# A change to a kernel

A Trainium2 kernel in raw Bass. Each change is traced through the code before it is run; then its result is given, and at the end why.

## The inputs

From the reference program:

~~~python
D_MODEL = 1024
BATCH = 1
SEQ = 512
DEPTH = 1
DEC_BATCH = 8
DEC_SEQ = 1
PAST_LEN = 1024
PAGE_SIZE = 128
D_RNN = D_MODEL
LRU_BLOCKS = 16
LRU_BW = D_RNN // LRU_BLOCKS
CONV_W = 4
LRU_C = 8.0
N_HEADS = 8
HEAD_DIM = 64
N_KV = 2
GROUP = N_HEADS // N_KV
D_Q = N_HEADS * HEAD_DIM
D_KV = N_KV * HEAD_DIM
ROPE_DIM = HEAD_DIM // 4
ROPE_THETA = 500000.0
CMP_LEN = 32
CMP_STRIDE = 16
CMP_HID = 256
SLC_BLOCK = 64
N_SEL = 16
WINDOW = 512
Q_BLOCK = 64
N_EXPERTS = 32
TOP_K = 4
D_FF = D_MODEL
SWIGLU_LIMIT = 7.0
SWIGLU_ALPHA = 1.702
EPS = 1e-6
NEG = -1e30
BIG = 1e30
kernel_name = 'hawk_nsa_moe_step'
~~~

The reference program's inputs, by name, type and shape:

~~~text
x_prompt: float32 [1, 512, 1024]
x_sample: float32 [8, 1, 1024]
page_table: int32 [8, 8]
cache_k_cmp: float32 [1, 80, 128, 2, 64]
cache_v_cmp: float32 [1, 80, 128, 2, 64]
cache_k_slc: float32 [1, 80, 128, 2, 64]
cache_v_slc: float32 [1, 80, 128, 2, 64]
cache_k_win: float32 [1, 8, 512, 2, 64]
cache_v_win: float32 [1, 8, 512, 2, 64]
state_h: float32 [1, 8, 1024]
state_conv: float32 [1, 8, 3, 1024]
g_mix: float32 [1, 1024]
w_in: float32 [1, 1024, 5400]
conv_w: float32 [1, 4, 1024]
conv_b: float32 [1, 1024]
lru_wa: float32 [1, 16, 64, 64]
lru_ba: float32 [1, 16, 64]
lru_wx: float32 [1, 16, 64, 64]
lru_bx: float32 [1, 16, 64]
lru_lambda: float32 [1, 1024]
g_q: float32 [1, 64]
g_k_cmp: float32 [1, 64]
g_k_slc: float32 [1, 64]
g_k_win: float32 [1, 64]
cmp_pos_k: float32 [1, 32, 64]
cmp_w1_k: float32 [1, 32, 64, 256]
cmp_w2_k: float32 [1, 256, 64]
cmp_pos_v: float32 [1, 32, 64]
cmp_w1_v: float32 [1, 32, 64, 256]
cmp_w2_v: float32 [1, 256, 64]
w_proj_a: float32 [1, 1024, 1024]
w_proj_b: float32 [1, 512, 1024]
w_out: float32 [1, 1024, 1024]
g_ffn: float32 [1, 1024]
router_w: float32 [1, 1024, 32]
router_b: float32 [1, 32]
exp_w_up: float32 [1, 32, 1024, 2048]
exp_b_up: float32 [1, 32, 2048]
exp_w_down: float32 [1, 32, 1024, 1024]
exp_b_down: float32 [1, 32, 1024]
~~~

## The kernel

This version passes the check below. Parts that the changes do not touch are left out, as marked.

~~~python
from contextlib import ExitStack
import math
import numpy as np
import concourse.bass as bass
from concourse import mybir
ALU = mybir.AluOpType
ACT = mybir.ActivationFunctionType
AX = mybir.AxisListType.X
F32 = mybir.dt.float32
I32 = mybir.dt.int32
U32 = mybir.dt.uint32
F32R = mybir.dt.float32r
P = 128
D = 1024
KD = D // P
NPR = 512
NSA = 8
NT = NPR + NSA
# ... lines 19 to 25 left out
HD = 64
NKV = 2
NG = 4
# ... lines 29 to 33 left out
TC = QC + KVC + 3 * NH
LP = 8
NCH = 32
CHS = PAST // 16
CF = 256
WIN = 512
NE = 32
TOPK = 4
RT = 5
# ... lines 43 to 48 left out
LIMIT = 7.0
ALPHA = 1.702
SLOT = 4096
NSLOT = 6
# ... lines 53 to 71 left out
def build(nc, d):
    ctx = ExitStack()
    with ctx:
        def sb(name, shape, dt=F32):
            return ctx.enter_context(nc.sbuf_tensor(name, shape, dt))
        def sem(name):
            return ctx.enter_context(nc.semaphore(name))
        def both(name, cols):
            with nc.sbuf_tensor(name, [P, cols], F32) as plain:
                pass
            return plain, ctx.enter_context(nc.sbuf_tensor(name + "_rounded", [P, cols], F32R))
        ring, ring_r = both("ring", NSLOT * SLOT)
        slab, slab_r = both("slab", KD * TC)
        xn_st, xn_r = both("xn", KD * NT)
        xn = xn_st[:, :].rearrange("p (k t) -> p k t", k=KD)
# ... lines 87 to 95 stand in the diff
        small = sb("small", [P, SMALL])
        bank = ctx.enter_context(nc.psum_tensor("bank", [P, 8, 512], F32))
# ... lines 98 to 108 left out
        causal = part(P)
# ... lines 110 to 142 left out
        NFRONT = j
        eslot = [(NFRONT + c) % NSLOT for c in range(6)]
        ebase = [16 * loads[s] for s in eslot]
# ... lines 146 to 156 left out
        Y = slab[:, 12 * NT:20 * NT].rearrange("p (m t) -> p m t", m=KD)
# ... lines 158 to 180 left out
        OA = [x.rearrange("p (g v e) -> p g v e", g=NG, v=NKV) for x in (qf[:, 576:1088], slab[:, 5120:5632])]
        sw2 = slab[:, 0:1024]
        sw2o = slab[:, 1024:1088]
# ... lines 184 to 190 stand in the diff
        tT = kvf[:, 0:KD * P].rearrange("p (k t) -> p k t", k=KD)
        xr = kvf[:, 1024:1024 + 2048].rearrange("p (b n) -> p b n", b=2)
        lg = kvf[:, 3072:3072 + RT * NE].rearrange("p (t e) -> p t e", t=RT)
        gd = [kvf[:, 3360:3360 + NE], kvf[:, 3520:3520 + NE]]
# ... lines 195 to 201 stand in the diff
        tokid = rcon[:, 200:200 + RT].bitcast(I32)
        m4 = qtf[:, 520:520 + RT * NE].rearrange("p (t e) -> p t e", t=RT)
        mx8 = qtf[:, 680:680 + RT * 8].rearrange("p (t k) -> p t k", t=RT)
        ix8 = qtf[:, 720:720 + RT * 8].rearrange("p (t k) -> p t k", t=RT)
        ixf = qtf[:, 760:760 + RT * 4].rearrange("p (t k) -> p t k", t=RT)
        gate = qtf[:, 780:780 + RT * 4].rearrange("p (t k) -> p t k", t=RT)
        rs = qtf[:, 800:832]
        posn = qtf[:, 832:832 + RT * NE].rearrange("p (t e) -> p t e", t=RT)
# ... lines 210 to 229 stand in the diff
            act_steps dve_steps pool_steps small_in ident_in page_in gains_in bd_in
            x_squared x_summed x_root xn_ready tok_done tok_copied ss_ready rs_root qk_ready qk_turned qk_dve qk_act
            kv_out ar_done ar_copied ag_done ag_gelu r_done i_done th_ready ti_ready xc_ready decay_ready gap_ready
            gap_root y_ready lam_ready lam_exp gates_t
# ... lines 234 to 244 stand in the diff
        x_in, wtok_in = ([sem(f"{n}{c}") for c in range(4)] for n in ("x_in", "wtok_in"))
        ring_in = [sem(f"ring_in{i}") for i in range(NSLOT)]
        block = ctx.enter_context(nc.Block())
        items = []
        for qt in range(QT_N):
            items.append(("cmp", qt, 0, 0))
            full = [("full", qt, b, g) for b in (1, 2) for g in range(NG)]
# ... lines 252 to 254 left out
        n_cmp = [sum(x[0] == "cmp" for x in items[:i + 1]) for i in range(len(items))]
        n_v = [a + b for a, b in zip(n_full, n_cmp)]
# ... lines 257 to 266 stand in the diff
            return P if k < QT_N else NSA
        frees = {"ar0": (S["ar_done"], 4), "ag0": (S["ag_done"], 4), "ar1": (S["ar_done"], 8), "ag1": (S["ag_done"], 8),
                 "xsk": (S["cs_done"], 4), "w1k": (S["cp_done"], 2), "xsv": (S["cs_done"], 8), "w1v": (S["cp_done"], 4),
                 "kslc": (S["smp_pe"], 2), "vslc": (S["smp_pe"], 9), "kwin": (S["smp_pe"], 3), "vwin": (S["smp_pe"], 7),
# ... lines 271 to 274 left out
        before = {}
# ... lines 276 to 282 left out
        def some_pages(eng, dst, pool, signal, first, n):
            with eng.Fori(first // 4, (first + n) // 4) as i:
                rows = [eng.value_load(pagetab[0:1, bass.ds(4 * i + u, 1)].bitcast(I32), min_val=0, max_val=d["n_phys"] - 1)
                        for u in range(4)]
                for u, page in enumerate(rows):
                    eng.dma_start(dst[:, bass.ds((4 * i + u) * P, P)], pool[bass.ds(page * P, P), :]).then_inc(signal, 16)
        @block.sync
        def _(sp):
            for c in range(4):
                sp.dma_start(xn[:, 2 * c:2 * c + 2, :], d["xT"][:, 2 * c:2 * c + 2, :]).then_inc(x_in[c], 16)
            for c in range(4):
                sp.dma_start(wtok[:, 2 * c:2 * c + 2, :], d["w_tok"][:, 2 * c:2 * c + 2, :]).then_inc(wtok_in[c], 16)
            def slots_free(name):
                for other in dict.fromkeys(before[name]):
                    sp.wait_ge(*frees[other])
            def load(name, src):
                slots_free(name)
                sp.dma_start(chunk(name)[:, 0:src.shape[1]], src).then_inc(ring_in[slot_of[name]], 16)
# ... lines 301 to 307 left out
            sp.wait_ge(S["page_in"], 16)
            sp.wait_ge(S["xn_ready"], KD)
# ... lines 310 to 316 left out
            sp.dma_start(chunk("kwin").rearrange("p (n k) -> p n k", n=NSA), d["k_win"])\
                .then_inc(ring_in[slot_of["kwin"]], 16)
            slots_free("vwin")
            for n in range(NSA):
                sp.dma_start(chunk("vwin")[:, n * WIN:(n + 1) * WIN].rearrange("p (t c) -> p t c", t=4),
                             d["v_win"][n].rearrange("(t p) c -> p t c", p=P)).then_inc(S["vwin_in"], 16)
            for c in range(2):
                load(f"ga{c}", d["w_ch"][4 + c])
                load(f"gb{c}", d["w_ch"][6 + c])
                load(f"pa{c}", d["w_pa"][c])
# ... lines 327 to 349 stand in the diff
            with sp.If(most > P):
# ... lines 351 to 357 stand in the diff
            mm = pe.matmul
            def two_halves(pair, lhsT, rhs, first, last):
                for h in (0, 1):
                    r = mm(bank[:, 2 * pair + h, 0:HN], lhsT, rhs[:, h * HN:(h + 1) * HN], start=first, stop=last)
# ... lines 362 to 407 left out
            for m in range(KD):
                for name, pair, done, freed in (("ar", 0, "ar_done", "ar_copied"), ("ag", 1, "ag_done", "ag_gelu")):
                    name += str(m // 4)
                    if m % 4 == 0:
                        pe.wait_ge(ring_in[slot_of[name]], count_of[name])
# ... lines 413 to 618 left out
            for m in range(KD):
                c = slice((m % 4) * P, (m % 4 + 1) * P)
                for x, (name, done, ks) in enumerate((("ga", "ga_done", KD), ("pa", "pa_done", KD),
# ... lines 622 to 635 left out
                    src = {"pa": Y, "pb": oT}.get(name[:2], xn)
# ... lines 637 to 665 left out
            def turn_tile(t):
                pe.wait_ge(S["t_ready"], t + 1)
                if t >= 2:
                    pe.wait_ge(S["y0_ready"], t - 1)
# ... lines 670 to 680 left out
            def turn_gates(t):
# ... lines 682 to 685 left out
                pe.transpose(bank[0:NE, 5, 0:RN], gd[t % 2][0:RN, :], ident[0:RN, 0:RN]).then_inc(S["gd_turned"], 1)
            def down_biases(t):
                pe.wait_ge(S["gd_copied"], t + 1)
                if t == RT - 1:
                    pe.wait_ge(S["y0_ready"], t)
                for h in range(2):
                    r = mm(bank[0:RN, 2 + h, :], gdT[0:NE, 0:RN], bdn[:, h * 512:(h + 1) * 512], start=True, stop=True)
                r.then_inc(S["bd_done"], 1)
            pe.wait_ge(S["m_ready"], KD)
            for t in range(RT + 2):
# ... lines 696 to 710 left out
                    turn_gates(t - 2)
                if t >= 2:
# ... lines 713 to 754 stand in the diff
            block_of(NE - 2, 0, True)
            block_of(NE - 1, 1, False)
            pe.wait_ge(S["ovf_ready"], 1)
            most = pe.value_load(ovf[0:1, 1:2].bitcast(I32), min_val=0, max_val=NT)
            with pe.If(most > P):
                with pe.Fori(0, NE) as e:
                    for b in range(4):
                        turn_rows(4 * e + (NE + b), b % 2)
                        block_of(4 * e + (NE + b), b % 2, False)
        @block.scalar
        def _(act):
# ... lines 766 to 768 left out
            for k in range(KD):
                if k % 2 == 0:
                    act.wait_ge(x_in[k // 2], 16)
                fn(xsq[:, k, :], xn[:, k, :], ACT.Square).then_inc(S["x_squared"], 1)
            act.wait_ge(S["x_summed"], 1)
            act.wait_ge(S["lam_ready"], 1)
            fn(split(rstd), halves(3), ACT.Sqrt, scale=1.0 / D, bias=eps1[:, 0:1]).then_inc(S["x_root"], 1)
            fn(lt[:, 1, :], lt[:, 0, :], ACT.Exp, scale=-1.0).then_inc(S["lam_exp"], 1)
# ... lines 777 to 781 left out
            for t in range(TT):
# ... lines 783 to 787 left out
                fn(kvraw[0:m, t, 512:792], bank[0:m, b + 2, 0:280], ACT.Copy).then_inc(S["tok_copied"], 1)
                act.wait_ge(S["ss_ready"], t + 1)
                fn(rsq[0:m, t, :], ssq[0:m, t, :], ACT.Sqrt, scale=1.0 / HD, bias=eps1[0:m, 0:1]).then_inc(S["rs_root"], 1)
                if t >= 1:
                    turned_queries(t - 1)
            def gates_of(m):
# ... lines 794 to 797 left out
                fn(split(A[:, j, :]), halves(2), ACT.Tanh, scale=0.5, bias=hb[:, 0, m:m + 1]).then_inc(S["th_ready"], 1)
                act.wait_ge(S["i_done"], m + 1)
                fn(split(IX[:, j, :]), halves(3), ACT.Tanh, scale=0.5, bias=hb[:, 1, m:m + 1]).then_inc(S["ti_ready"], 1)
# ... lines 801 to 880 left out
            def turned(i):
# ... lines 882 to 889 left out
                if kind == "cmp":
                    fn(PT[:, i % 2, 0, 0:256], bank[:, 4, 0:256], ACT.Copy).then_inc(S["att_ta"], 1)
                else:
                    n = (qt + 1) * P
                    fn(PT[:, i % 2, :, 0:n], bank[:, 4:6, 0:n], ACT.Copy).then_inc(S["att_ta"], 1)
            act.wait_ge(S["ck_done"], 2)
            fn(ckT[:, :], bank[:, 0, :], ACT.Copy)
            fn(cv[:, :, :], bank[:, 2, :].rearrange("p (t c) -> p t c", t=4), ACT.Copy).then_inc(S["ck_act"], 1)
            act.wait_ge(S["ck_copied"], 2 * NG)
            exponentials(0)
            R = slice(0, NROW)
            for i in range(len(items)):
                if i == len(items) - 1:
                    act.wait_ge(S["smp_max"], 1)
                    fn(sw[R, 0:512], sw[R, 0:512], ACT.Exp, scale=SCALE, bias=stat[R, 8:9], accum_out=stat[R, 9:10])\
                        .then_inc(S["smp_act"], 1)
# ... lines 906 to 908 left out
            for b in (2, 1):
                act.wait_ge(S["smp_max"], 4 - b)
                fn(stat[R, 12:13], stat[R, 11:12], ACT.Exp, scale=SCALE, bias=stat[R, 8:9])
                if b == 1:
                    src, out = sw[R, :], sw[R, :]
                else:
                    src, out = bank[R, 5, 1:WIN], sw[R, 1:WIN]
                fn(out, src, ACT.Exp, scale=SCALE, bias=stat[R, 8:9], accum_out=stat[R, 9:10]).then_inc(S["smp_act"], 1)
            for m in range(KD):
                for x, done in ((0, "ga_done"), (1, "gb_done")):
# ... lines 919 to 921 left out
                    fn(split(sg[:, x, :]), halves(2 * x), ACT.Tanh, scale=0.5).then_inc(S["sg_ready"], 1)
            def turned_gates(t):
                act.wait_ge(S["gd_turned"], t + 1)
                if t >= 1:
                    act.wait_ge(S["bd_done"], t)
                fn(gdT[0:NE, 0:RN], bank[0:NE, 5, 0:RN], ACT.Copy).then_inc(S["gd_copied"], 1)
            for t in range(RT + 2):
# ... lines 929 to 936 left out
                if t < RT:
                    act.wait_ge(S["xm_ready"], t + 1)
                    fn(sq_rows[0:RN, :], xm[0:RN, t % 3, :], ACT.Square, accum_out=stat[0:RN, 0:1]).then_inc(S["ss2"], 1)
                    act.wait_ge(S["ss2"], t + 1)
                    fn(stat[0:RN, 1:2], stat[0:RN, 0:1], ACT.Sqrt, scale=1.0 / D, bias=eps1[0:RN, 0:1]).then_inc(S["rstd2"], 1)
                if 1 <= t <= RT:
                    act.wait_ge(S["ex_in"], t)
                    x = ixf[0:RN, t - 1, :]
# ... lines 945 to 975 stand in the diff
            block_of(NE - 2, 0, True)
            block_of(NE - 1, 1, False)
            act.wait_ge(S["ovf_ready"], 1)
            most = act.value_load(ovf[0:1, 1:2].bitcast(I32), min_val=0, max_val=NT)
# ... lines 980 to 986 stand in the diff
            v = nc.vector
# ... lines 988 to 995 left out
            v.tensor_scalar(negc[:, :, :], cmask[:, :, :], 1.0, -NEG, ALU.subtract, ALU.mult).then_inc(S["lam_ready"], 1)
# ... lines 997 to 1098 left out
            def prompt_rows(vv):
                src = kT[:, 0, 0:NPR] if vv == 0 else bank[:, 7, :]
                src = src.rearrange("p (c l two) -> p two l c", c=NCH, l=LP)
# ... lines 1102 to 1129 left out
            for f in range(2):
                for h in range(2):
                    src = ghp[:, 1, f, h * 32:(h + 1) * 32].rearrange("p (o c) -> p o c", o=1).to_broadcast([P, 4, 32])
# ... lines 1133 to 1247 left out
            one(v.tensor_scalar(stat[R, 8:9], stat[R, 10:11], -SCALE, None, ALU.mult), S["smp_max"])
# ... lines 1249 to 1251 left out
            one(v.tensor_reduce(sw[R, 512:576], sw[R, 0:512].rearrange("p (n c) -> p c n", n=NSA), AX, ALU.add), S["smp_dve"])
            def branch_max(b):
# ... lines 1254 to 1264 left out
                if b:
                    dve.wait_ge(S["smp_pe"], 4)
                    one(v.memset(sw[R, 0:1], 0.0))
                one(v.tensor_scalar(stat[R, 8:9], stat[R, 10:11], -SCALE, None, ALU.mult), S["smp_max"])
            def branch_turned(b, tiles):
                dve.wait_ge(S["smp_act"], 3 - b)
# ... lines 1271 to 1275 left out
                dve.wait_ge(S["smp_pe"], 8 - 2 * b)
                one(v.tensor_copy(pt[:, 0:tiles * NROW], bank[:, 6, 0:tiles * NROW]), S["smp_dve"])
            def branch_out(b):
                dve.wait_ge(S["smp_pe"], 9 - 2 * b)
# ... lines 1280 to 1284 left out
                one(v.scalar_tensor_tensor(oS[R, :], sw2o[R, :], stat[R, 17 + b:18 + b], oS[R, :], ALU.mult, ALU.add), S["smp_dve"])
            branch_max(1)
            dve.wait_ge(S["smp_pe"], 4)
            pt = PT[:, 0, 0:2, :].rearrange("p a k -> p (a k)")
            one(v.tensor_copy(pt[:, 0:256], bank[:, 6, 0:256]), S["smp_dve"])
# ... lines 1290 to 1293 left out
            dve.wait_ge(S["smp_pe"], 5)
# ... lines 1295 to 1309 left out
            dve.wait_ge(S["smp_pe"], 10)
            for kv in range(NKV):
                one(v.tensor_copy(oT[kv * HD:(kv + 1) * HD, :, NPR:NT],
                                  bank[0:HD, 7, 0:NROW].rearrange("p (n g v) -> p v g n", n=NSA, g=NG)[:, kv, :, :]),
                    S["smp_dve"] if kv else None)
            for m in range(KD):
# ... lines 1316 to 1318 left out
                dve.wait_ge(S["sg_ready"], 2 * m + 2)
                dve.wait_ge(S["pb_done"], m + 1)
# ... lines 1321 to 1326 stand in the diff
                if t >= 3:
# ... lines 1328 to 1372 left out
            def first_rows(t):
                dve.wait_ge(S["bd_done"], t + 1)
                x = xm[N, t % 3, :].rearrange("p (h n) -> p h n", h=2)
                one(v.tensor_tensor(x, x, bank[N, 2:4, :], ALU.add), S["y0_ready"])
            for t in range(RT + 2):
# ... lines 1378 to 1385 left out
                if t == RT:
                    places(RT - 1)
                    one(v.tensor_reduce(ovf[N, 0:1], bank[N, 5, P + NE:P + 2 * NE], AX, ALU.max))
# ... lines 1389 to 1438 stand in the diff
            dma(ident[:, :], d["ident"]).then_inc(S["ident_in"], 16)
            dma(pagetab[0:1, :].bitcast(I32), d["pages"]).then_inc(S["page_in"], 16)
            dma(gain.rearrange("p h c -> p (h c)"), d["gains"]).then_inc(S["gains_in"], 16)
            pool.wait_ge(S["qk_ready"], TT)
            dma(oT_st[:, 0:2 * KD * P], d["blockw"]).then_inc(S["bd_in"], 16)
            for t in range(TT):
                m = fraction(t)
                dma(d["o_kv"][t * P:t * P + m, :], kvraw[0:m, t, 0:KVC]).then_inc(S["kv_out"], 16)
            dma(d["o_vwin"][:, WIN - 1, :], kvraw[0:NSA, QT_N, VC + 2 * P:VC + 3 * P]).then_inc(S["kv_out"], 16)
            dma(table, d["table0"]).then_inc(S["table_in"], 16)
            dma(trow[NT:NT + P, :], d["zeros"]).then_inc(S["table_in"], 16)
            dma(d["y"][NT:NT + P, :], d["zeros"]).then_inc(S["table_in"], 16)
            dma(d["o_kwin"][:, :, 0:WIN - 1], d["k_win"][:, :, 1:WIN]).then_inc(S["outs_done"], 16)
            dma(d["o_vwin"][:, 0:WIN - 1, :], d["v_win"][:, 1:WIN, :]).then_inc(S["outs_done"], 16)
            pool.wait_ge(S["qk_dve"], TT)
            dma(d["o_kwin"][:, :, WIN - 1], kT[:, 2, NPR:NT], allow_slow_non_contiguous=True).then_inc(S["outs_done"], 16)
# ... lines 1455 to 1459 left out
            dma(w2.rearrange("p v f c -> p (v f c)"), d["w2"]).then_inc(S["w2_in"], 16)
            dma(d["o_h"], hout).then_inc(S["outs_done"], 16)
            dma(d["o_pconv"], pconv).then_inc(S["outs_done"], 16)
            dma(d["o_sconv"], xps).then_inc(S["outs_done"], 16)
            pool.wait_ge(S["ck_copied"], 2 * NG)
            dma(smask[0:NROW, :], d["smask"]).then_inc(S["smask_in"], 16)
            pool.wait_ge(S["smp_dve"], 8)
            dma(gffn[:, :], d["g_ffn"]).then_inc(S["router_in"], 16)
            dma(bdn[:, :], d["b_down"]).then_inc(S["router_in"], 16)
            dma(rwt.rearrange("p k e -> p (k e)"), d["router_w"]).then_inc(S["router_in"], 16)
            dma(rcon[:, 0:200], d["rcon"]).then_inc(S["router_in"], 16)
            dma(tokid, d["tokid"]).then_inc(S["router_in"], 16)
            def first_rows_out(t):
                pool.wait_ge(S["y0_ready"], t + 1)
                dma(d["y"][t * RN:(t + 1) * RN, :], xm[0:RN, t % 3, :]).then_inc(y0_out[t % 3], 16)
            pool.wait_ge(S["kv_out"], 16 * (TT + 1))
# ... lines 1476 to 1482 stand in the diff
                    pool.wait_ge(S["t_ready"], t + 1)
                    dma(trow[t * RN:(t + 1) * RN, :], tn[0:RN, t % 2, :]).then_inc(t_out[t % 2], 16)
                if t + 2 < RT:
                    dma(xr[0:RN, t % 2, :], d["x_rows"][(t + 2) * RN:(t + 3) * RN, :]).then_inc(x_rows_in[t % 2], 16)
                if t >= 2:
                    pool.wait_ge(S["ent_ready"], t - 1)
                    for k in range(TOPK):
                        pool.indirect_dma_start(out=table, out_offset=bass.IndirectOffsetOnAxis(ap=dsti[0:RN, t - 2, k:k + 1].bitcast(U32), axis=0),
                                                in_=pairs[0:RN, t - 2, k, :].bitcast(I32), in_offset=None)\
                            .then_inc(S["scattered"], 16)
                    if t < RT:
                        first_rows_out(t - 2)
            pool.wait_ge(S["scattered"], 16 * RT * TOPK)
            for b in (0, 1):
                pool.wait_ge(t_out[b], 16 * ((RT + 1 - b) // 2))
            def gather(n, par, row):
                dma(ent[par][:, :], table[bass.ds(row, P), :]).then_inc(S["ent_in"], 16)
                pool.wait_ge(S["ent_in"], 16 * n + 16)
                pool.sem_inc(S["pool_steps"], 1)
                pool.indirect_dma_start(out=GX[par][:, :], out_offset=None, in_=trow[:, :],
                                        in_offset=bass.IndirectOffsetOnAxis(ap=ent[par][:, 0:1].bitcast(U32), axis=0))\
                    .then_inc(S["xg_in"], 16)
            def add_rows(n, par):
                pool.wait_ge(S["y_scaled"], n + 2)
                pool.sem_inc(S["pool_steps"], 1)
                pool.indirect_dma_start(out=d["y"][:, :], out_offset=bass.IndirectOffsetOnAxis(ap=ent[par][:, 0:1].bitcast(U32), axis=0),
                                        in_=YR[par], in_offset=None, compute_op=ALU.add).then_inc(S["y_added"], 16)
                pool.wait_ge(S["y_added"], 16 * n + 16)
# ... lines 1511 to 1530 left out
def _constants():
# ... lines 1532 to 1542 left out
    half = HD // 8
# ... lines 1544 to 1568 left out
def _layouts(x):
# ... lines 1570 to 1588 left out
    def cols(a):
# ... lines 1590 to 1601 left out
    flat = lambda a: a.reshape(P, -1)
# ... lines 1603 to 1626 left out
    d["k_slc"] = x["cache_k_slc"][0].transpose(0, 2, 3, 1).reshape(phys * P, P)
    d["v_slc"] = x["cache_v_slc"][0].reshape(phys * P, P)
    d["k_win"] = x["cache_k_win"][0].transpose(2, 3, 0, 1).reshape(P, NSA, WIN)
    d["v_win"] = x["cache_v_win"][0].reshape(NSA, WIN, P)
    d["smask"] = c["smask"]
    d["g_ffn"] = np.broadcast_to(x["g_ffn"][0], (P, D))
    d["b_down"] = x["exp_b_down"][0]
    d["router_w"] = flat(x["router_w"][0].reshape(KD, P, NE).transpose(1, 0, 2))
    d["rbias"] = np.broadcast_to(x["router_b"][0], (P, NE))
    d["rcon"] = np.concatenate([d.pop("rbias"), c["rcon"]], 1)
# ... lines 1637 to 1645 stand in the diff
def kernel(**inputs):
    import concourse.bacc as bacc
# ... lines 1648 to 1669 left out
~~~

## The check

Each version is built for the chip and then run in the instruction-level simulator with its race detector on. The run must end, and the outputs must be finite and agree with the reference within bounds. A version can fail by a data race, a semaphore race, a deadlock, NaN or inf, wrong values, a read of memory that it has not written, or a refusal by the build. The simulator fills memory that was never written with NaN and refuses most reads of bytes that still belong to an earlier tile.

## Change 1, to the kernel above

~~~diff
--- before.py
+++ after.py
@@ -87,9 +87,10 @@
         wide, wide_r = both("wide", TT * (QC + KVC + 3 * NH))
         qraw = wide[:, 0:TT * QC].rearrange("p (t c) -> p t c", t=TT)
         kvraw = wide[:, TT * QC:].rearrange("p (t c) -> p t c", t=TT)
-        qT = sb("qT", [P, NG, NT])
+        qT_st, qT_r = both("qT", NG * NT)
+        qT = qT_st[:, :].rearrange("p (g t) -> p g t", g=NG)
         kT = sb("kT", [P, 3, NT])
-        oT_st = sb("oT", [P, NG * NT])
+        oT_st, oT_r = both("oT", NG * NT)
         oT = oT_st[:, :].rearrange("p (g t) -> p g t", g=NG)
         ident = sb("ident", [P, P])
         SMALL = 1670
@@ -184,7 +185,7 @@
         mT = slab[:, 0:KD * NT].rearrange("p (k t) -> p k t", k=KD)
         sg = slab[:, 4160:4160 + 2 * NT].rearrange("p (b t) -> p b t", b=2)
         mb = slab[:, 5200:5200 + NT]
-        sq_rows = oT_st[:, 0:D]
+        sq_rows = kT[:, :, :].rearrange("p b t -> p (b t)")[:, 0:D]
         xm = slab[:, 5120:5120 + 3 * D].rearrange("p (b n) -> p b n", b=3)
         tn = slab[:, 8288:8288 + 2048].rearrange("p (b n) -> p b n", b=2)
         kvf = kvraw[:, :, :].rearrange("p t c -> p (t c)")
@@ -195,7 +196,7 @@
         gdT = kvf[:, 3392:3392 + P]
         gffn = qf[:, 0:D]
         bdn = qf[0:NE, D:2 * D]
-        qtf = qT[:, :, :].rearrange("p g t -> p (g t)")
+        qtf = qT_st
         rwt = qtf[:, 0:KD * NE].rearrange("p (k e) -> p k e", k=KD)
         rcon = qtf[:, 256:256 + 4 * NE + 128 + 8]
         rbias, iota_e, slot_e, tri = rcon[:, 0:32], rcon[:, 32:64], rcon[:, 64:96], rcon[:, 96:96 + RN]
@@ -210,20 +211,22 @@
         dst = qtf[:, 992:992 + RT * 4].rearrange("p (t k) -> p t k", t=RT)
         dsti = qtf[:, 1012:1012 + RT * 4].rearrange("p (t k) -> p t k", t=RT)
         pairs = qtf[:, 1032:1032 + RT * 8].rearrange("p (t k x) -> p t k x", t=RT, k=4)
-        ohall = xn[:, 0:2, :].rearrange("p k t -> p (k t)")[:, 0:RT * 4 * NE]\
-            .rearrange("p (t k e) -> p t k e", t=RT, k=4)
-        bup = oT_st[:, D:D + 512].rearrange("p (e c) -> p e c", e=NE)
+        ohall = qtf[:, 1080:1080 + RT * 4 * NE].rearrange("p (t k e) -> p t k e", t=RT, k=4)
         GX = [slab[:, b * D:(b + 1) * D] for b in (0, 1)]
-        XT = [slab[:, (2 + b) * D:(3 + b) * D].rearrange("p (k t) -> p k t", k=KD) for b in (0, 1)]
-        HH, HL = [slab_r[:, (4 + b) * D:(5 + b) * D].rearrange("p (k t) -> p k t", k=KD) for b in (0, 1)]
-        HHf = slab_r[:, 4 * D:5 * D].bitcast(F32)
+        XH, XL, HH, HL = [slab_r[:, (2 + b) * D:(3 + b) * D].rearrange("p (k t) -> p k t", k=KD) for b in range(4)]
+        XHf, HHf = [slab_r[:, (2 + b) * D:(3 + b) * D].bitcast(F32) for b in (0, 2)]
         YR = [slab[:, (6 + b) * D:(7 + b) * D] for b in (0, 1)]
-        AA = [slab[:, 8192 + b * 512:8704 + b * 512] for b in (0, 1)]
+        AA = slab[:, 8192:8704]
+        SG = slab[:, 8704:9216]
         UU = [slab[:, 9216 + b * 512:9728 + b * 512] for b in (0, 1)]
-        SG = [wide[:, SLOT + b * 512:SLOT + (b + 1) * 512] for b in (0, 1)]
-        bu2 = [wide[:, SLOT + 1024 + b * 16:SLOT + 1040 + b * 16] for b in (0, 1)]
-        WH = [xn_r[:, 0:SLOT], wide_r[:, 0:SLOT]]
+        pick_r = slab_r[:, 10240:10368]
+        pick = causal[:, 0:NE]
+        HALF = SLOT // 2
+        WH = [xn_r[:, 0:HALF], xn_r[:, HALF:2 * HALF], wide_r[:, 0:HALF], wide_r[:, HALF:2 * HALF],
+              wide_r[:, 2 * HALF:3 * HALF], qT_r[:, 0:HALF]]
         WHf = [w.bitcast(F32) for w in WH]
+        bias_raw = oT_st[:, 0:2 * D]
+        bias_r = oT_r[:, 0:2 * D]
         trow = nc.dram_tensor("token_rows", (NT + P, D), F32).ap()
         table = nc.dram_tensor("slot_table", (NE * SLOTS, 2), I32).ap()
         S = {n: sem(n) for n in """
@@ -234,11 +237,13 @@
             xsk_in xsv_in xsv_in_pool kslc_in vslc_in w2_in
             cs_done p1_copied gh_raw xp_ready vt_done cp_done pp_copied ghp_raw gh_gelu hrep_ready ck_done ck_copied ck_act
             att_s att_max att_p att_pc att_ce att_cs att_ta att_pa att_pv att_o vwin_in
-            smp_pe smp_dve smp_act smp_max smask_in bias_ready u_ready ua_ready
+            smp_pe smp_dve smp_act smp_max smask_in
             ga_done pa_done gb_done pb_done sg_ready m_ready
             wo_done router_in xm_ready ss2 rstd2 t_ready t_turned t_copied lg_done ex_in ex_done gd_ready gd_turned
             gd_copied bd_done y0_ready m4_ready pos_done ent_ready table_in scattered bup_in ovf_ready
-            xg_in ent_in x_turned xt_ready ring_used up_read sig_ready h_ready hh_ready hl_ready wh_ready wl_ready y_scaled y_added
+            bias_hi bias_ready pick_ready pick_set
+            xg_in ent_in x_turned xh_ready xl_ready half_used up_read sig_ready h_ready h_turned hh_ready hl_ready
+            wh_ready wl_ready y_scaled y_added
             outs_done""".split()}
         x_rows_in, t_out = ([sem(f"{n}{b}") for b in (0, 1)] for n in ("x_rows_in", "t_out"))
         y0_out = [sem(f"y0_out{b}") for b in range(3)]
@@ -257,10 +262,10 @@
         turned_at = {x[1]: i for i, x in enumerate(items) if x[0] == "out"}
         def halves(pair, n=HN):
             return bank[:, 2 * pair:2 * pair + 2, 0:n]
-        def expert_slot(c):
-            return ring[:, eslot[c] * SLOT:(eslot[c] + 1) * SLOT]
-        def expert_slot_low(c):
-            return ring_r[:, eslot[c] * SLOT:(eslot[c] + 1) * SLOT]
+        order = (0, 2, 1, 3)
+        def half_of(c, h):
+            a = eslot[c] * SLOT + h * HALF
+            return slice(a, a + HALF)
         def split(x):
             return x.rearrange("p (h t) -> p h t", h=2)
         def fraction(k):
@@ -327,23 +332,15 @@
                 load(f"pb{c}", d["w_pb"][c])
             load("wo0", d["w_out"][0])
             load("wo1", d["w_out"][1])
-            order = (0, 2, 1, 3)
             def expert_chunk(e, c):
-                dst = ring[:, eslot[c] * SLOT:(eslot[c] + 1) * SLOT]
-                if c < 4:
-                    q = order[c]
-                    src = d["w_up"][bass.ds(e * D, D), q * 512:(q + 1) * 512].rearrange("(k p) n -> p k n", p=P)
-                    dst = dst.rearrange("p (k n) -> p k n", k=KD)
-                else:
-                    src = d["w_down"][bass.ds(e * D + (c - 4) * 512, 512), :].rearrange("(f p) n -> p f n", p=P)
-                    dst = dst.rearrange("p (f n) -> p f n", f=4)
-                sp.dma_start(dst, src).then_inc(ring_in[eslot[c]], 16)
+                sp.dma_start(ring[:, eslot[c] * SLOT:(eslot[c] + 1) * SLOT], d["w_exp"][bass.ds((e * 6 + c) * P, P), :])\
+                    .then_inc(ring_in[eslot[c]], 16)
             for c in range(6):
                 sp.wait_ge(*frees[owner[eslot[c]]])
                 expert_chunk(0, c)
             with sp.Fori(1, NE) as e:
                 for c in range(6):
-                    sp.wait_ge(S["ring_used"], 6 * e + c - 5)
+                    sp.wait_ge(S["half_used"], 12 * e + 2 * c + 2)
                     expert_chunk(e, c)
             sp.wait_ge(S["ovf_ready"], 1)
             most = sp.value_load(ovf[0:1, 1:2].bitcast(I32), min_val=0, max_val=NT)
@@ -351,7 +348,7 @@
                 with sp.Fori(0, NE) as e:
                     for b in range(4):
                         for c in range(6):
-                            sp.wait_ge(S["ring_used"], 24 * e + 6 * (NE + b) + c - 5)
+                            sp.wait_ge(S["half_used"], 48 * e + 12 * (NE + b) + 2 * c + 2)
                             expert_chunk(e, c)
         @block.tensor
         def _(pe):
@@ -713,42 +710,67 @@
                     down_biases(t - 2)
             def turn_rows(n, par):
                 pe.wait_ge(S["xg_in"], 16 * n + 16)
-                pe.wait_ge(S["xt_ready"], n + 1)
                 for k in range(KD):
                     r = pe.transpose(bank[:, 6 + k // 4, (k % 4) * P:(k % 4 + 1) * P], GX[par][:, k * P:(k + 1) * P], ident[:, :])
                 r.then_inc(S["x_turned"], 1)
+            def turn_hidden(n, hf):
+                pe.wait_ge(S["h_ready"], 2 * n + hf + 1)
+                for f in range(4):
+                    r = pe.transpose(bank[:, 6 + hf, f * P:(f + 1) * P], UU[hf][:, f * P:(f + 1) * P], ident[:, :])
+                r.then_inc(S["h_turned"], 1)
+            def up_chunk(n, c):
+                pe.wait_ge(S["up_read"], 4 * n + c + 1)
+                if c == 0:
+                    pe.wait_ge(S["pick_set"], n + 1)
+                    pe.wait_ge(S["xh_ready"], n + 1)
+                    pe.wait_ge(S["xl_ready"], n + 1)
+                q = order[c]
+                mm(bank[:, c, :], pick_r, bias_r[:, q * 512:(q + 1) * 512], start=True, stop=False)
+                for h in range(2):
+                    pe.wait_ge(S["wh_ready"], 12 * n + 2 * c + h + 1)
+                    pe.wait_ge(S["wl_ready"], 12 * n + 2 * c + h + 1)
+                    wh = WH[(2 * c + h) % 6].rearrange("p (k n) -> p k n", k=4)
+                    wl = ring_r[:, half_of(c, h)].rearrange("p (k n) -> p k n", k=4)
+                    for k in range(4):
+                        for x, (a, w) in enumerate(((XH, wh), (XH, wl), (XL, wh))):
+                            r = mm(bank[:, c, :], a[:, 4 * h + k, :], w[:, k, :], start=False,
+                                   stop=h == 1 and k == 3 and x == 2)
+                    r.then_inc(S["half_used"], 1)
+            def down_half(n, c, h):
+                pe.wait_ge(S["wh_ready"], 12 * n + 2 * c + h + 1)
+                pe.wait_ge(S["wl_ready"], 12 * n + 2 * c + h + 1)
+                wh = WH[(2 * c + h) % 6].rearrange("p (f n) -> p f n", f=2)
+                wl = ring_r[:, half_of(c, h)].rearrange("p (f n) -> p f n", f=2)
+                for f in range(2):
+                    k = 4 * (c - 4) + 2 * h + f
+                    for y in range(2):
+                        cols = slice(y * 512, (y + 1) * 512)
+                        for x, (a, w) in enumerate(((HH, wh), (HH, wl), (HL, wh))):
+                            r = mm(bank[:, 4 + y, :], a[:, k, :], w[:, f, cols],
+                                   start=k == 0 and x == 0, stop=k == KD - 1 and x == 2)
+                r.then_inc(S["half_used"], 1)
             def block_of(n, par, following):
-                for c in range(4):
-                    pe.wait_ge(ring_in[eslot[c]], 16 * n + 16 + ebase[c])
-                    if c == 0:
-                        pe.wait_ge(S["xt_ready"], n + 2)
-                    pe.wait_ge(S["up_read"], 4 * n + c + 1)
-                    w = ring[:, eslot[c] * SLOT:(eslot[c] + 1) * SLOT].rearrange("p (k n) -> p k n", k=KD)
-                    for f in range(4):
-                        for k in range(KD):
-                            r = mm(bank[:, c, f * P:(f + 1) * P], w[:, k, f * P:(f + 1) * P], XT[par][:, k, :],
-                                   start=k == 0, stop=k == KD - 1)
-                    r.then_inc(S["ring_used"], 1)
-                for c in (4, 5):
-                    pe.wait_ge(S["wl_ready"], 2 * n + c - 3)
-                    pe.wait_ge(S["hl_ready"], 2 * n + c - 3)
-                    if c == 4:
-                        pe.wait_ge(S["y_scaled"], n + 1)
-                    elif following:
-                        turn_rows(n + 1, 1 - par)
-                    wl = expert_slot_low(c).rearrange("p (f n) -> p f n", f=4)
-                    wh = WH[c - 4].rearrange("p (f n) -> p f n", f=4)
-                    for f in range(4):
-                        k = 4 * (c - 4) + f
-                        for h in range(2):
-                            cols = slice(h * 512, (h + 1) * 512)
-                            for x, (a, w) in enumerate(((HH, wh), (HH, wl), (HL, wh))):
-                                r = mm(bank[:, 4 + h, :], a[:, k, :], w[:, f, cols],
-                                       start=k == 0 and x == 0, stop=k == KD - 1 and x == 2)
-                    r.then_inc(S["ring_used"], 1)
+                for c in range(3):
+                    up_chunk(n, c)
+                turn_hidden(n, 0)
+                up_chunk(n, 3)
+                pe.wait_ge(S["y_scaled"], n + 1)
+                pe.wait_ge(S["hh_ready"], 2 * n + 1)
+                pe.wait_ge(S["hl_ready"], 2 * n + 1)
+                down_half(n, 4, 0)
+                turn_hidden(n, 1)
+                down_half(n, 4, 1)
+                pe.wait_ge(S["hh_ready"], 2 * n + 2)
+                pe.wait_ge(S["hl_ready"], 2 * n + 2)
+                if following:
+                    turn_rows(n + 1, 1 - par)
+                down_half(n, 5, 0)
+                down_half(n, 5, 1)
             pe.wait_ge(S["xm_ready"], RT)
+            pe.wait_ge(S["y0_ready"], RT)
+            pe.wait_ge(S["bias_ready"], 3)
+            pe.sem_inc(S["half_used"], 12)
             turn_rows(0, 0)
-            pe.wait_ge(S["y0_ready"], RT)
             with pe.Fori(0, NE // 2 - 1) as pair:
                 block_of(2 * pair, 0, True)
                 block_of(2 * pair + 1, 1, True)
@@ -945,31 +967,59 @@
                     fn(x, x, ACT.Exp, bias=stat[0:RN, 2:3], accum_out=stat[0:RN, 3:4]).then_inc(S["ex_done"], 1)
                 if t >= RT:
                     turned_gates(t - 2)
-            act.sem_inc(S["xt_ready"], 1)
+            act.wait_ge(S["bup_in"], 32)
+            fn(bias_r[0:NE, :], bias_raw[0:NE, :], ACT.Copy).then_inc(S["bias_ready"], 1)
+            fn(WH[0][NE:2 * NE, :], bias_raw[NE:2 * NE, :], ACT.Copy).then_inc(S["bias_hi"], 1)
             act.sem_inc(S["y_scaled"], 1)
-            def turned_rows(n, par):
+            def high_half(n, c, h):
+                if h == 0:
+                    act.wait_ge(ring_in[eslot[c]], 16 * n + 16 + ebase[c])
+                act.wait_ge(S["half_used"], 12 * n + 2 * c + h + 7)
+                fn(WH[(2 * c + h) % 6], ring[:, half_of(c, h)], ACT.Copy).then_inc(S["wh_ready"], 1)
+            def turned_rows(n):
                 act.wait_ge(S["x_turned"], n + 1)
-                fn(XT[par][:, :, :], bank[:, 6:8, :].rearrange("p b (k t) -> p (b k) t", k=4), ACT.Copy)\
-                    .then_inc(S["xt_ready"], 1)
+                fn(XH, bank[:, 6:8, :].rearrange("p b (k t) -> p (b k) t", k=4), ACT.Copy).then_inc(S["xh_ready"], 1)
+            def gated(n, hf):
+                act.wait_ge(S["up_read"], 4 * n + 2 * hf + 5)
+                fn(SG, AA, ACT.Gelu_apprx_sigmoid).then_inc(S["sig_ready"], 1)
+            def turned_hidden(n, hf):
+                act.wait_ge(S["h_turned"], 2 * n + hf + 1)
+                fn(HH[:, 4 * hf:4 * hf + 4, :], bank[:, 6 + hf, :].rearrange("p (f t) -> p f t", f=4), ACT.Copy)\
+                    .then_inc(S["hh_ready"], 1)
+            def lead(n):
+                for c, h in ((0, 0), (0, 1), (1, 0), (1, 1), (2, 0)):
+                    high_half(n, c, h)
             def block_of(n, par, following):
-                for hf in range(2):
-                    act.wait_ge(S["up_read"], 4 * n + 2 * hf + 5)
-                    fn(SG[hf], AA[hf], ACT.Sigmoid, scale=ALPHA).then_inc(S["sig_ready"], 1)
-                    if hf == 0:
-                        act.wait_ge(ring_in[eslot[4]], 16 * n + 16 + ebase[4])
-                        fn(WH[0], expert_slot(4), ACT.Copy).then_inc(S["wh_ready"], 1)
-                    act.wait_ge(S["h_ready"], 2 * n + hf + 1)
-                    fn(HH[:, 4 * hf:4 * hf + 4, :].rearrange("p f t -> p (f t)"), UU[hf], ACT.Copy)\
-                        .then_inc(S["hh_ready"], 1)
-                    if hf == 0:
-                        act.wait_ge(ring_in[eslot[5]], 16 * n + 16 + ebase[5])
-                        fn(WH[1], expert_slot(5), ACT.Copy).then_inc(S["wh_ready"], 1)
+                high_half(n, 2, 1)
+                high_half(n, 3, 0)
+                gated(n, 0)
+                high_half(n, 3, 1)
+                high_half(n, 4, 0)
+                high_half(n, 4, 1)
+                turned_hidden(n, 0)
+                high_half(n, 5, 0)
+                gated(n, 1)
+                high_half(n, 5, 1)
                 if following:
-                    turned_rows(n + 1, 1 - par)
-                act.wait_ge(S["ring_used"], 6 * n + 6)
+                    high_half(n + 1, 0, 0)
+                turned_hidden(n, 1)
+                if following:
+                    high_half(n + 1, 0, 1)
+                    turned_rows(n + 1)
+                    high_half(n + 1, 1, 0)
+                    high_half(n + 1, 1, 1)
+                    high_half(n + 1, 2, 0)
+                act.wait_ge(S["half_used"], 12 * n + 24)
                 fn(YR[par].rearrange("p (b n) -> p b n", b=2), bank[:, 4:6, :], ACT.Copy, scale=entf[par][:, 1:2])\
                     .then_inc(S["y_scaled"], 1)
-            turned_rows(0, 0)
+            act.wait_ge(S["bd_done"], RT)
+            act.wait_ge(S["y0_ready"], RT)
+            act.wait_ge(S["bias_ready"], 3)
+            turned_rows(0)
+            for c, h in ((0, 0), (0, 1), (1, 0), (1, 1)):
+                high_half(0, c, h)
+            act.wait_ge(S["scattered"], 16 * RT * TOPK)
+            high_half(0, 2, 0)
             with act.Fori(0, NE // 2 - 1) as pair:
                 block_of(2 * pair, 0, True)
                 block_of(2 * pair + 1, 1, True)
@@ -980,7 +1030,8 @@
             with act.If(most > P):
                 with act.Fori(0, NE) as e:
                     for b in range(4):
-                        turned_rows(4 * e + (NE + b), b % 2)
+                        turned_rows(4 * e + (NE + b))
+                        lead(4 * e + (NE + b))
                         block_of(4 * e + (NE + b), b % 2, False)
         @block.vector
         def _(dve):
@@ -1321,6 +1372,7 @@
                 one(v.scalar_tensor_tensor(split(mb), split(sg[:, 1, :]), 1.0, halves(3), ALU.add, ALU.mult))
                 one(v.tensor_tensor(mT[:, m, :], mT[:, m, :], mb, ALU.add), S["m_ready"])
             N = slice(0, RN)
+            v.memset(bias_raw[2 * NE:P, :], 0.0).then_inc(S["bias_ready"], 1)
             def residual(t):
                 dve.wait_ge(S["wo_done"], t + 1)
                 dve.wait_ge(x_rows_in[t % 2], 16 * (t // 2 + 1))
@@ -1389,50 +1441,78 @@
                     one(v.tensor_copy(ovf[N, 1:2].bitcast(I32), ovf[N, 0:1]), S["ovf_ready"])
                 if t >= 2:
                     first_rows(t - 2)
-            dve.wait_ge(S["bup_in"], 16)
+            dve.wait_ge(S["bias_hi"], 1)
+            v.tensor_tensor(bias_r[NE:2 * NE, :], bias_raw[NE:2 * NE, :], WHf[0][NE:2 * NE, :], ALU.subtract)\
+                .then_inc(S["bias_ready"], 1)
+            v.tensor_tensor(pick, ident[:, 0:NE], ident[:, NE:2 * NE], ALU.add).then_inc(S["pick_ready"], 1)
             dve.wait_ge(y0_out[0], 32)
             dve.sem_inc(S["up_read"], 4)
-            def block_of(n, e, par):
-                one_bias = bu2[par]
-                v.tensor_copy(one_bias, bup[:, bass.ds(e, 1), :].rearrange("p o c -> p (o c)")).then_inc(S["bias_ready"], 1)
-                dve.wait_ge(S["bias_ready"], n + 1)
-                for hf in range(2):
-                    dve.wait_ge(S["ring_used"], 6 * n + 2 * hf + 1)
-                    for f in range(4):
-                        c = 4 * hf + f
-                        r = v.tensor_scalar(AA[hf][:, f * P:(f + 1) * P], bank[:, 2 * hf, f * P:(f + 1) * P],
-                                            one_bias[:, c:c + 1], LIMIT, ALU.add, ALU.min)
-                    r.then_inc(S["up_read"], 1)
-                    dve.wait_ge(S["ring_used"], 6 * n + 2 * hf + 2)
-                    for f in range(4):
-                        c = KD + 4 * hf + f
-                        r = v.tensor_scalar(UU[hf][:, f * P:(f + 1) * P], bank[:, 2 * hf + 1, f * P:(f + 1) * P],
-                                            one_bias[:, c:c + 1], LIMIT, ALU.add, ALU.min)
-                    r.then_inc(S["up_read"], 1)
-                    dve.wait_ge(S["up_read"], 4 * n + 2 * hf + 6)
-                    v.tensor_scalar(UU[hf], UU[hf], -LIMIT, 1.0, ALU.max, ALU.add).then_inc(S["u_ready"], 1)
-                    dve.wait_ge(S["u_ready"], 2 * n + hf + 1)
-                    v.tensor_tensor(UU[hf], UU[hf], AA[hf], ALU.mult).then_inc(S["ua_ready"], 1)
-                    dve.wait_ge(S["ua_ready"], 2 * n + hf + 1)
-                    dve.wait_ge(S["sig_ready"], 2 * n + hf + 1)
-                    v.tensor_tensor(UU[hf], UU[hf], SG[hf], ALU.mult).then_inc(S["h_ready"], 1)
-                    dve.wait_ge(S["hh_ready"], 2 * n + hf + 1)
-                    half = slice(4 * hf, 4 * hf + 4)
-                    v.tensor_tensor(HL[:, half, :].rearrange("p f t -> p (f t)"), UU[hf],
-                                    HHf[:, hf * 512:(hf + 1) * 512], ALU.subtract).then_inc(S["hl_ready"], 1)
-                    if hf == 0:
-                        for c in (4, 5):
-                            dve.wait_ge(S["wh_ready"], 2 * n + c - 3)
-                            v.tensor_tensor(expert_slot_low(c), expert_slot(c), WHf[c - 4], ALU.subtract).then_inc(S["wl_ready"], 1)
-            with dve.Fori(0, NE // 2) as pair:
-                block_of(2 * pair, 2 * pair, 0)
-                block_of(2 * pair + 1, 2 * pair + 1, 1)
+            dve.wait_ge(S["pick_ready"], 1)
+            def low_half(n, c, h):
+                dve.wait_ge(S["wh_ready"], 12 * n + 2 * c + h + 1)
+                v.tensor_tensor(ring_r[:, half_of(c, h)], ring[:, half_of(c, h)], WHf[(2 * c + h) % 6], ALU.subtract)\
+                    .then_inc(S["wl_ready"], 1)
+            def low_rows(n):
+                dve.wait_ge(S["xh_ready"], n + 1)
+                v.tensor_tensor(XL, bank[:, 6:8, :].rearrange("p b (k t) -> p (b k) t", k=4),
+                                XHf.rearrange("p (k t) -> p k t", k=KD), ALU.subtract).then_inc(S["xl_ready"], 1)
+            def pick_expert(e):
+                v.tensor_copy(pick_r, pick[:, bass.ds(e, 1)].to_broadcast([P, P])).then_inc(S["pick_set"], 1)
+            def gate_part(n, hf):
+                dve.wait_ge(S["half_used"], 12 * n + 4 * hf + 14)
+                v.tensor_scalar(AA, bank[:, 2 * hf, :], LIMIT, None, ALU.min).then_inc(S["up_read"], 1)
+            def hidden_part(n, hf):
+                dve.wait_ge(S["half_used"], 12 * n + 4 * hf + 16)
+                v.tensor_scalar(UU[hf], bank[:, 2 * hf + 1, :], LIMIT, -LIMIT, ALU.min, ALU.max).then_inc(S["up_read"], 1)
+                dve.wait_ge(S["up_read"], 4 * n + 2 * hf + 6)
+                dve.wait_ge(S["sig_ready"], 2 * n + hf + 1)
+                v.scalar_tensor_tensor(UU[hf], UU[hf], 1.0, SG, ALU.add, ALU.mult).then_inc(S["h_ready"], 1)
+            def low_hidden(n, hf):
+                dve.wait_ge(S["hh_ready"], 2 * n + hf + 1)
+                v.tensor_tensor(HL[:, 4 * hf:4 * hf + 4, :].rearrange("p f t -> p (f t)"), bank[:, 6 + hf, :],
+                                HHf[:, hf * 512:(hf + 1) * 512], ALU.subtract).then_inc(S["hl_ready"], 1)
+            def lead(n, e):
+                pick_expert(e)
+                low_rows(n)
+                for c in (0, 1):
+                    for h in (0, 1):
+                        low_half(n, c, h)
+            def block_of(n, e, following):
+                low_half(n, 2, 0)
+                low_half(n, 2, 1)
+                gate_part(n, 0)
+                low_half(n, 3, 0)
+                low_half(n, 3, 1)
+                hidden_part(n, 0)
+                low_half(n, 4, 0)
+                low_half(n, 4, 1)
+                gate_part(n, 1)
+                low_hidden(n, 0)
+                low_half(n, 5, 0)
+                low_half(n, 5, 1)
+                hidden_part(n, 1)
+                if following:
+                    pick_expert(e + 1)
+                    low_half(n + 1, 0, 0)
+                low_hidden(n, 1)
+                if following:
+                    low_half(n + 1, 0, 1)
+                    low_rows(n + 1)
+                    low_half(n + 1, 1, 0)
+                    low_half(n + 1, 1, 1)
+            lead(0, 0)
+            with dve.Fori(0, NE // 2 - 1) as pair:
+                block_of(2 * pair, 2 * pair, True)
+                block_of(2 * pair + 1, 2 * pair + 1, True)
+            block_of(NE - 2, NE - 2, True)
+            block_of(NE - 1, NE - 1, False)
             dve.wait_ge(S["ovf_ready"], 1)
             most = dve.value_load(ovf[0:1, 1:2].bitcast(I32), min_val=0, max_val=NT)
             with dve.If(most > P):
                 with dve.Fori(0, NE) as e:
                     for b in range(4):
-                        block_of(4 * e + (NE + b), e, b % 2)
+                        lead(4 * e + (NE + b), e)
+                        block_of(4 * e + (NE + b), e, False)
         @block.gpsimd
         def _(pool):
             dma = pool.dma_start
@@ -1476,7 +1556,8 @@
             for t in range(2):
                 dma(xr[0:RN, t, :], d["x_rows"][t * RN:(t + 1) * RN, :]).then_inc(x_rows_in[t], 16)
             pool.wait_ge(S["m_ready"], KD)
-            dma(bup.rearrange("p e c -> p (e c)"), d["b_up"]).then_inc(S["bup_in"], 16)
+            for x in (0, 1):
+                dma(bias_raw[x * NE:(x + 1) * NE, :], d["b_up"]).then_inc(S["bup_in"], 16)
             pool.wait_ge(S["table_in"], 48)
             for t in range(RT + 2):
                 if t < RT:
@@ -1637,9 +1718,10 @@
     d["tokid"] = c["tokid"]
     d["table0"] = c["table0"]
     d["zeros"] = np.zeros((P, D), f)
-    d["b_up"] = flat(x["exp_b_up"][0].reshape(NE, 2 * KD, P).transpose(2, 0, 1))
-    d["w_up"] = x["exp_w_up"][0].reshape(NE * D, 2 * D)
-    d["w_down"] = x["exp_w_down"][0].reshape(NE * D, D)
+    d["b_up"] = x["exp_b_up"][0]
+    up = x["exp_w_up"][0].reshape(NE, KD, P, 4, 512).transpose(0, 3, 2, 1, 4)[:, [0, 2, 1, 3]]
+    down = x["exp_w_down"][0].reshape(NE, 2, 4, P, D).transpose(0, 1, 3, 2, 4)
+    d["w_exp"] = np.concatenate([up.reshape(NE, 4, P, SLOT), down.reshape(NE, 2, P, SLOT)], 1).reshape(NE * 6 * P, SLOT)
     return {n: np.ascontiguousarray(a) for n, a in d.items()}, phys
 _OUTPUTS = {"y": (NT + P, D), "o_kv": (NT, KVC), "o_kwin": (P, NSA, WIN), "o_vwin": (NSA, WIN, P),
             "o_h": (P, KD, 9), "o_pconv": (P, KD, 3), "o_sconv": (P, KD, NSA, 4)}
~~~

### Trace

1. Hunks in order.
 - qT and oT become plain/F32R pairs.
 - `sq_rows` moves from oT to kT. `qtf` becomes `qT_st`. `ohall` moves from xn to qT columns 1080:1720.
 - The slab and WH maps change: XH/XL, single AA/SG, `pick_r`, six WH halves, `bias_raw`/`bias_r`.
 - Semaphores: `half_used`, `h_turned`, `xh_ready`, `xl_ready`, `pick_*` and `bias_hi` come in; `ring_used`, `xt_ready`, `u_ready` and `ua_ready` go.
 - SP loads from `w_exp`.
 - PE gets split up-projections with tokens on partitions, and a transpose of the hidden rows.
 - ACT and DVE get per-half high/low splits, `Gelu_apprx_sigmoid` and a bias split.
 - Pool loads `b_up` twice. The host layout changes.

2. Sizes. Sizes in bytes are unchanged by the pairs: qT and oT are 4*520 = 2080 columns each, and 2048 fit for WH[5] and `bias_r`. `ohall` ends at 1080+640 = 1720, clear of `pairs` at 1032:1072. kT flat has 1560 columns; `sq_rows` takes 1024, while the `o_kwin` DMA source sits at 1552:1560. With kvraw 792 wide, slab has 8*1304 = 10432 columns and `pick_r` ends at 10368. wide has 6520 and WH[4] ends at 6144.

3. Layout. `transpose(0, 3, 2, 1, 4)` gives [NE,4,P,KD,512], then [0,2,1,3] matches `order`. A 2048-column half holds k = 4h..4h+3 of 512; for the down weights it holds two rows of 1024. Bank 0 is q0 (gate), bank 1 q2 (linear), bank 2 q1, bank 3 q3. DVE reads `bank[:, 2 * hf, :]` as gate and 2hf+1 as linear, which agrees.

4. Maths. The old code used (clip(u)+1)*a*sigmoid(1.702a). The new code feeds AA = min(a,7) to `Gelu_apprx_sigmoid`, a*sigmoid(1.702a), and multiplies by UU+1. These agree. The bias: `pick` has ones at rows e and e+32, bias_r rows 0:32 hold the high part, 32:64 the remainder, 64:128 the memset zeros. The matmul yields high plus low for every token. It starts the whole bank's group with `start=True`; later ones accumulate. The Trainium skill's PSUM page allows this, as one group occupies each bank.

5. Bias production. The two DMAs wait for `m_ready` KD, after all pb matmuls read oT; the memset follows the same point on DVE. ACT waits for `bup_in` 32, both transfers in full. It writes WH[0] rows 32:64; DVE waits for `bias_hi` and subtracts; both SBUF inputs start in quadrant 1. `bias_ready` collects memset, ACT and DVE; every wait asks for 3, the total, so no partial mix satisfies it. ACT waits for 3 before overwriting WH[0]. The rows written by memset go through the plain name; zero bits need no rounding, and `oT_rounded`'s own writers all produce F32R. Whether the builder looks across the alias is unprinted.

6. `half_used` starts at 12. SP for block e chunk c waits for 12e+2c+2: e=1, c=0 gives 14, so chunk 0 of block 0 is used. e=31, c=5 gives 384 = 12+372, the end of block 30. `high_half` waits for 12n+j+7 with j=2c+h: n=0, j=5 needs 12, free at once; j=6 needs 13, exactly WH[0]'s first use. In overflow 48e+12(NE+b) equals 12n. DVE reads of WH precede `wl_ready`, which PE waits for.

7. `up_read` starts at 4. PE chunk c waits for 4n+c+1, the previous block's read of bank c. The gate wait is 12n+14 (chunk 0 done) or 12n+18; hidden is 12n+16 or 12n+20. All match 12+12n+2(c+1).

8. Does single AA or SG get overwritten? `gate_part(n,1)` follows `hidden_part(n,0)`, which waited for `sig_ready` 2n+1, so ACT has read AA. `gated(n,1)` follows `turned_hidden(n,0)`, whose `h_turned` depends on `h_ready`, so DVE has read SG. UU's same-engine read waits for `up_read` 4n+2hf+6. UU's next overwrite follows `low_hidden`, after the PE transpose.

9. Banks 6 and 7. Rows n are read by ACT then DVE; PE waits for `xh_ready` and `xl_ready` n+1 before `turn_hidden`. `turn_rows(n + 1)` waits for `hh_ready` and `hl_ready` 2n+2. XH is single, but `x_turned` for n+1 comes after all up matmuls of n, and the skill's TensorE page states matmuls complete in program order. `pick_r` is rewritten after 12n+20, past all four bias matmuls. Banks 4 and 5 wait for `y_scaled` n+1.

10. Does `pick_expert(0)` overwrite tn? `pick_r` 10240:10368 overlaps tn slot 1, 9312:10336, which Pool sends out, and `lead` writes it before any wait on a gather. DVE did wait for `y0_out[0]` 32, which needs row tiles 0 and 3. Pool's loop issues only tiles 0, 1, 2 (`if t < RT`), so tile 3 is issued beyond the `pool.wait_ge(t_out[b], ...)` lines. Thus 32 implies both tn slots have drained. Closed.

11. WH over router data. WH[2] covers gffn/bdn, WH[3] and WH[4] cover tT, xr, lg, gd and gdT (up to 6112). ACT waits for `bd_done` RT and `y0_ready` RT first. WH[5] covers `dsti` and `pairs`, read by Pool DMAs; ACT waits for `scattered` 320 before it. `ovf` and `ent` are defined in left-out lines, so their place cannot be checked.

12. Deadlock trace, block n. ACT enters with halves 0..4 made. Half 5 needs block n-1 finished. Halves 6 and 7 need halves 0 and 1 used, covered by `lead`. DVE lows 6,7 then permit `hidden_part(n,0)`; ACT has made 8 and 9 (needing 2 and 3 used) before waiting for `h_turned`. Lows 8,9 precede gate 1; half 10 is already made, and half 11 follows `gated(n,1)` and needs 5 used. DVE's `low_half(n+1,0,0)` stands before `low_hidden(n,1)`; ACT makes that half before `turned_hidden(n,1)`, needing only half 6 used and a load gated at 12n+14. Half (n+1,2,0) needs half 10 used, which PE reaches after `turn_rows`. No cycle. Last block: `following` False drops the matching items on all three. Overflow adds `turned_rows` and `lead` on ACT against `lead` on DVE, with equal counts.

13. YR reuse: ACT still passes `x_turned` for n+1 before writing YR of n, so the link to Pool's gathers is kept; Pool's calling loop is left out. HH for n+1 is written after `h_turned`, behind the older down matmuls.

14. Operands: partition starts are 0, 32 and 64; DVE takes at most one PSUM tensor in each new instruction; each matmul covers one bank. Semaphores grow by three net.

15. Weighing: no fault found. The riskiest new access is the `pick_r` write over tn, closed by `y0_out[0]` 32 behind Pool's `t_out` waits. What remains is unseen tenants of wide, kT or qT and the rounding check on the memset rows. The forecast is a pass.

Verdict before the run: it passes the check (chance of passing: 82 in 100).

### Result

The version read memory that it had not written, or went out of bounds.

~~~text
RuntimeError: Attempt to read data for sbuf tensor oT_rounded (id: 18) accessed memory that's potentially conflicting with
  - oT (line 80, 
~~~

## Trying a fix

The message, cut after "(line 80,", says that a read through `oT_rounded` met bytes belonging to `oT`. Both names share the same bytes. `bias_r` is 128 partitions of `oT_rounded`, and the new first matmul of `up_chunk` reads all of them. ACT writes rows 0:32 through `bias_r`, DVE rows 32:64, but the new `v.memset(bias_raw[2 * NE:P, :], 0.0)` writes rows 64:128 only through `oT`. Zero bits are right, yet their latest writer has the other name. A repair can write those rows through `bias_r` after the memset and before the matmul. An ACT copy does so in the form already used for rows 0:32. ACT must first wait for the memset. The other printed F32R operands, WH, `XH`, `XL`, `HH`, `HL`, `ring_r` and `pick_r`, are written through rounded names.

~~~diff
--- before.py
+++ after.py
@@ -969,4 +969,6 @@
                     turned_gates(t - 2)
             act.wait_ge(S["bup_in"], 32)
+            act.wait_ge(S["bias_ready"], 1)
+            fn(bias_r[2 * NE:P, :], bias_raw[2 * NE:P, :], ACT.Copy)
             fn(bias_r[0:NE, :], bias_raw[0:NE, :], ACT.Copy).then_inc(S["bias_ready"], 1)
             fn(WH[0][NE:2 * NE, :], bias_raw[NE:2 * NE, :], ACT.Copy).then_inc(S["bias_hi"], 1)
~~~

All 128 rows now have a writer under `oT_rounded`. ACT's wait for 1 can be met only by the memset, since ACT's own increment follows it and DVE's follows `bias_hi`. The total stays 3, and the new copy completes before the next ACT copy's increment. No space is added. The remaining risk is a second fault hidden by this one, such as an unseen tenant of qT or wide, or the approximate gelu. Chance of passing: 77 in 100.

The patched version passed the check.

The pass confirms that rows 64:128 needed a writer under `oT_rounded`; the patched version was not run on a chip. The patch only quiets the check: ACT copies zeros onto the same zeros, so the matmul's operands are unchanged. It costs one more ACT copy and a wait of ACT for the memset. Limiting the bias matmul to rows 0:64 of `pick_r` and `bias_r` would need neither, but no run tested it.

## Why change 1 failed

The deciding rule is the check's own: most reads are refused when their bytes still belong to an earlier tile, here when they were last written under the other name. Before the change `oT` had no rounded name, so every printed read and write of `oT_st` used one name.

A chip has no such names. The rows hold zeros, `pick` is zero there too, and `bias_ready` at 3 orders the memset before the matmul. Only the checker objects; no chip run shows it.

The trace in hindsight. Step 5 went wrong. It reached the exact place and wrote: "The rows written by memset go through the plain name; zero bits need no rounding". It tested the values and the rounding, but not ownership, then set the doubt aside as "Whether the builder looks across the alias is unprinted". The check's own text refuses most reads of bytes that still belong to an earlier tile, and `both` shows the plain tensor closed before the rounded one opens. Listing the writers of `bias_r` by partition range, against a matmul that reads 128 rows, would have shown the gap at 64:128.

Step 15 named the rounding check on the memset rows as a remaining risk, close to the place but for the wrong reason, and ranked the `pick_r` write over `tn` above it. On a recount, the `half_used` and `up_read` values in steps 6 and 7 hold, and the patched version passed with them unchanged.

To carry over. When one SBUF region carries a plain and a rounded tensor name, list for each read through one name which partitions were last written under that same name, constant fill rows included. For most reads, correct bytes written through the other name do not satisfy this checker.
